# A change to a kernel

A Trainium2 kernel in raw Bass. Each change is traced through the code before it is run; then its result is given, and at the end why.

## The inputs

From the reference program:

~~~python
D_MODEL = 1024
BATCH = 1
SEQ = 256
DEPTH = 2
HEAD_DIM = 64
MIX_WIDTH = D_MODEL
FOX_HEADS = MIX_WIDTH // (2 * HEAD_DIM)
DSA_HEADS = MIX_WIDTH // (2 * HEAD_DIM)
MOBA_HEADS = MIX_WIDTH // HEAD_DIM
FOX_W = FOX_HEADS * HEAD_DIM
DSA_W = DSA_HEADS * HEAD_DIM
MOBA_W = MOBA_HEADS * HEAD_DIM
ROT_DIM = HEAD_DIM // 4
ROPE_THETA = 500000.0
Q_BLOCK = 128
IDX_HEADS = 8
IDX_DIM = 64
DSA_TOPK = 256
MOBA_BLOCK = 256
MOBA_TOPK = 3
MOBA_Q_CHUNK = 64
MEM_TOKENS = 256
MEM_HEADS = 4
MEM_HEAD_DIM = 64
MEM_W = MEM_HEADS * MEM_HEAD_DIM
D_FF = 2816
RMS_EPS = 1e-6
EVEN_SPLITS = (FOX_W, FOX_W, FOX_W, FOX_HEADS,
               DSA_W, DSA_W, DSA_W,
               IDX_HEADS * IDX_DIM, IDX_DIM, IDX_HEADS)
EVEN_IN = sum(EVEN_SPLITS)
EVEN_OFFSETS = tuple(sum(EVEN_SPLITS[:i + 1]) for i in range(len(EVEN_SPLITS) - 1))
kernel_name = 'hybrid_fox_dsa_moba_macaron'
~~~

The reference program's inputs, by name, type and shape:

~~~text
x: float32 [1, 256, 1024]
mem: float32 [1, 256, 1024]
ffn1_norm: float32 [2, 1024]
ffn1_w_in: float32 [2, 1024, 5632]
ffn1_w_out: float32 [2, 2816, 1024]
mix_norm: float32 [2, 1024]
even_w_in: float32 [1, 1024, 3664]
even_b_forget: float32 [1, 8]
fox_q_norm: float32 [1, 64]
fox_k_norm: float32 [1, 64]
dsa_q_norm: float32 [1, 64]
dsa_k_norm: float32 [1, 64]
odd_w_in: float32 [1, 1024, 3072]
moba_q_norm: float32 [1, 64]
moba_k_norm: float32 [1, 64]
mix_w_out: float32 [2, 1024, 1024]
mem_norm_x: float32 [2, 1024]
mem_norm_m: float32 [2, 1024]
mem_wq: float32 [2, 1024, 256]
mem_wkv: float32 [2, 1024, 512]
mem_q_norm: float32 [2, 64]
mem_k_norm: float32 [2, 64]
mem_wo: float32 [2, 256, 1024]
ffn2_norm: float32 [2, 1024]
ffn2_w_in: float32 [2, 1024, 5632]
ffn2_w_out: float32 [2, 2816, 1024]
~~~

## The kernel

This version passes the check below. Parts that the changes do not touch are left out, as marked.

~~~python
from contextlib import ExitStack
import numpy as np
import concourse.bass as bass
from concourse import mybir
ALU = mybir.AluOpType
ACT = mybir.ActivationFunctionType
F32 = mybir.dt.float32
F32R = mybir.dt.float32r
BF16 = mybir.dt.bfloat16
AX = mybir.AxisListType
P = 128
D = 1024
T = 2
SEQ = T * P
KC = D // P
FF = 2816
FJ = FF // P
HD = 64
ROT = HD // 4
HALF = ROT // 2
DEPTH = 2
UNIT = 1024
RAW = 6
AHEAD = 4
ROUND = 12
TOPK = min(256, SEQ // 4)
IDX_HEADS = 8
FOX_HEADS = 8
# ... lines 29 to 32 left out
EPS = 1e-6
SMALL = HD + FOX_HEADS + IDX_HEADS
C_ID, C_TRI, C_ONE, C_NEG, C_COS, C_SIN, C_HALF, C_END = 0, 128, 256, 384, 512, 528, 544, 560
HEAD_GAINS = ["fox_q", "fox_k", "dsa_q", "dsa_k", "moba_q", "moba_k", "mem_q0", "mem_k0", "mem_q1", "mem_k1"]
# ... lines 37 to 44 left out
def blocks_of(l):
    if l == 0:
        w = FOX_HEADS * HD
        fq, fk, fv, _, dq, dk, dv, iq, _ = np.cumsum([0, w, w, w, FOX_HEADS, w, w, w, IDX_HEADS * HD])
        return [("iq", iq), ("small", None), ("fq", fq), ("fk", fk), ("fv", fv), ("dq", dq), ("dk", dk), ("dv", dv)]
    return [("q0", 0), ("k0", 1024), ("v0", 2048), ("q1", 512), ("k1", 1536), ("v1", 2560)]
def unit_list():
    units, start = [], {}
    def add(name, l, more):
# ... lines 54 to 67 left out
def build(nc, x, mem, stream, gain_cols, gain_rows, consts, picks, out):
# ... lines 69 to 71 left out
    def sb(name, shape, dt=F32):
        return ctx.enter_context(nc.sbuf_tensor(name, shape, dt))
    def sem(name):
        return ctx.enter_context(nc.semaphore(name))
# ... lines 76 to 79 left out
    memh = sb("memh", [P, T, D])
    t_hi = sb("t_hi", [P, KC, SEQ], F32R)
    t_lo = sb("t_lo", [P, KC, SEQ], F32R)
# ... lines 83 to 88 left out
    heads_raw = sb("heads_raw", [P, T, 512])
    squares = sb("squares", [P, T, 512])
    rope_tmp = sb("rope_tmp", [P, 4, T, 8, HALF])
    qk_t = sb("qk_t", [P, 16, SEQ])
    idx_t = sb("idx_t", [P, 5, SEQ])
    v_tok = sb("v_tok", [P, T, 1024])
    mem_kt = sb("mem_kt", [P, 2, SEQ])
    mem_v = sb("mem_v", [P, T, 256])
    probs = sb("probs", [P, 2, 2, 512])
    probs_t = sb("probs_t", [P, 2, 2, 512])
    small = sb("small", [P, T, 2 * IDX_HEADS])
    forget = sb("forget", [P, 6, T, FOX_HEADS])
    cum = sb("cum", [CUM_ROWS, SEQ], F32R)
    neg_cum = sb("neg_cum", [CUM_ROWS, SEQ], F32R)
    pick = sb("pick", [CUM_ROWS, FOX_HEADS, SEQ], F32R)
    relu_d = sb("relu_d", [P, 2, 384])
    score = sb("score", [P, 384])
    top8 = sb("top8", [P, T, 8])
    sel_mask = sb("sel_mask", [P, 384], BF16)
    ctab = sb("ctab", [P, C_END])
    id_bf = sb("id_bf", [P, P], BF16)
    neg_bf = sb("neg_bf", [P, P], BF16)
    gcols = sb("gcols", [P, 10 * KC + len(HEAD_GAINS)])
    rot = sb("rot", [P, len(ROTATED), 4, T, HALF])
    grows = sb("grows", [P, ROW_END])
# ... lines 114 to 119 stand in the diff
    row_max = sb("row_max", [P, 2, 4])
    row_sum = sb("row_sum", [P, 2, 4])
# ... lines 122 to 136 stand in the diff
    unit_used = sem("unit_used")
    x_landed = [sem(f"x_landed{t}") for t in range(T)]
    mem_landed, tables_landed, rows_landed = sem("mem_landed"), sem("tables_landed"), sem("rows_landed")
    picks_landed = sem("picks_landed")
    masks_ready = sem("masks_ready")
# ... lines 142 to 149 stand in the diff
    tile_done, tile_taken = sem("tile_done"), sem("tile_taken")
    hms_ready, hrs_ready = sem("hms_ready"), sem("hrs_ready")
    heads_ready = sem("heads_ready")
    heads_tr, heads_stored = sem("heads_tr"), sem("heads_stored")
    dots_done, relu_done, score_done = sem("dots_done"), sem("relu_done"), sem("score_done")
    abs_ready, ln_ready, log_ready = sem("abs_ready"), sem("ln_ready"), sem("log_ready")
    cum_done, cum_stored = sem("cum_done"), sem("cum_stored")
    sel_ready = sem("sel_ready")
    s_done, max_done, exp_done, prob_done = sem("s_done"), sem("max_done"), sem("exp_done"), sem("prob_done")
    ptr_done, pt_stored, pv_done = sem("ptr_done"), sem("pt_stored"), sem("pv_done")
    ohi_done, olo_done = sem("ohi_done"), sem("olo_done")
    act_chain, dve_chain = sem("act_chain"), sem("dve_chain")
    out_stored = sem("out_stored")
    ident = ctab[:, C_ID:C_ID + P]
    tri_ones = ctab[:, C_TRI:C_ONE + P]
# ... lines 165 to 167 left out
    halves = ctab[:, C_HALF:C_HALF + 16].rearrange("p (t n) -> p t n", t=T)
    head_gain = {n: gcols[:, 10 * KC + i:10 * KC + i + 1] for i, n in enumerate(HEAD_GAINS)}
    b_forget = grows[:, ROT * len(ROTATED):ROW_END]
    PROJ = []
    def block(phase, l, first, name, n_units, ncols, **kw):
        b = dict(phase=phase, l=l, first=first, name=name, n_units=n_units, ncols=ncols, i=len(PROJ),
                 nh=0, gain=None, rope=False, scale=False, dst=[], v=None, bank=2 if name == "small" else 0)
# ... lines 175 to 177 left out
    for l in range(DEPTH):
        u = start["proj", l]
        for name, _ in blocks_of(l):
# ... lines 181 to 187 left out
            else:
# ... lines 189 to 191 left out
                kw = dict(nh=8, gain=f"{kind}_{part}", rope=kind != "fox", scale=part == "q",
                          dst=[qk_t[:, at:at + 2], qk_t[:, at + 2:at + 4]])
# ... lines 194 to 199 left out
    BLOCK = {(b["name"], b["l"]): b for b in PROJ}
    for b in PROJ:
        before = [c for c in PROJ[:b["i"]] if c["l"] == b["l"] and c["bank"] == b["bank"]]
        b["before"] = before[-1]["i"] if before and b["name"] != "memq" else None
    NORM = {(name, l): 4 * l + i for l in range(DEPTH) for i, name in enumerate(("ffn1", "proj", "memq", "ffn2"))}
    ROWS_NORM = sorted(NORM, key=NORM.get)
    ROWS_NORM.insert(2, "mem")
    ROWS_NORM = {name: n for n, name in enumerate(ROWS_NORM)}
# ... lines 208 to 229 left out
    def mixing(l):
        items = []
# ... lines 232 to 268 left out
        else:
# ... lines 270 to 272 left out
            for i in range(4):
                units("q0", i)
            for i in range(4):
                units("k0", i, *([("turn", block_named("q0"))] if i == 2 else []))
            units("v0", 0)
            units("v0", 1)
            units("v0", 2, ("turn", block_named("k0")), step[0])
# ... lines 280 to 286 left out
            units("k1", 2, ("turn", block_named("q1")))
            units("k1", 3)
            units("v1", 0)
            units("v1", 1)
            units("v1", 2, ("turn", block_named("k1")), step[4])
            units("v1", 3)
        units("memkv", 0, step[5])
        units("memkv", 1, step[6])
        units("memkv", 2, step[7])
        units("memkv", 3)
        for k in range(KC):
            items.append(("out", "mixout", l, k))
            if k in (1, 3):
                items.append(step[8 + k // 2])
        return spread(items)
    def crossing(l):
        ns = pairs_in["mem", l]
        step = [attend(ns, s) for s in range(4)]
        items = [("unit", BLOCK["memq", l], 0), ("unit", BLOCK["memq", l], 1), ("turn", BLOCK["memkv", l])]
        if l == 0:
            items += [("mem_turn", i, 1, acc[2:4]) for i in range(4)]
        items += [("mean", BLOCK["memq", l]), ("scale", BLOCK["memq", l]), ("turn", BLOCK["memq", l])]
        return items + [step[0], step[1], step[2], ("out", "memo", l, 0), step[3], ("out", "memo", l, 1)]
    def spread(items):
        got, due = [], []
        for item in items:
            got.append(item)
            if item[0] in ("unit", "out"):
                got.extend(due)
                due = []
            if last_of(item) and item[1]["nh"]:
                b = item[1]
                due = ([("mean", b), ("scale", b)] if b["gain"] else []) + ([("rotate", b)] if b["rope"] else [])
                got.append(due.pop(0))
        assert not due
        return got
    ORDER = {("mix", l): mixing(l) for l in range(DEPTH)} | {("cross", l): crossing(l) for l in range(DEPTH)}
    STAGES = [(name, l) for l in range(DEPTH) for name in ("mix", "cross")]
    BEFORE, pv, turns, quarters = {}, 0, 0, 0
    for stage in STAGES:
        for i, item in enumerate(ORDER[stage]):
            BEFORE[stage, i] = dict(pv=pv, turns=turns, quarters=quarters)
            pv += item[0] == "heads" and item[3] is not None
            turns += item[0] == "turn"
            quarters += item[0] == "mem_turn"
    LOOPS, PER = (FJ - 2) // 4, 4
    assert LOOPS * PER == FJ - 2 and 3 * PER == ROUND and ROUND % RAW == 0 and ROUND % AHEAD == 0
    def up_units(u0, j):
        return u0 + 2 if j == 0 else u0 + 3 * j + 1
    blk = ctx.enter_context(nc.Block())
    @blk.sync
    def _(sp):
        def load(u, slot):
            sp.dma_start(raw[:, slot, :], stream[bass.ds(u, 1)].rearrange("a p f -> p (a f)")).then_inc(raw_landed[slot], 16)
        for t in range(T):
            sp.dma_start(h[:, t], x.rearrange("o (t p) d -> p (o t) d", p=P)[:, t]).then_inc(x_landed[t], 16)
        sp.dma_start(ctab[:], consts).then_inc(tables_landed, 16)
        sp.dma_start(gcols[:], gain_cols).then_inc(tables_landed, 16)
        for u in range(RAW):
            load(u, u)
        sp.dma_start(grows[:], gain_rows.broadcast_to([P, ROW_END])).then_inc(rows_landed, 16)
        sp.dma_start(pick_f32, picks.rearrange("p (n s) -> p n s", n=FOX_HEADS)).then_inc(picks_landed, 16)
        sp.dma_start(memh[:], mem.rearrange("o (t p) d -> p (o t) d", p=P)).then_inc(mem_landed, 16)
# ... lines 350 to 353 left out
        for u in range(N_UNITS // RAW * RAW, N_UNITS):
            sp.wait_ge(lo_ready, u - RAW + 1)
            load(u, u % RAW)
        for t in range(T):
            sp.wait_ge(h_ready, 4 * (4 * DEPTH - 1) + 2 * t + 2)
            sp.dma_start(out.rearrange("o (t p) d -> p (o t) d", p=P)[:, t], h[:, t]).then_inc(out_stored, 16)
        sp.wait_ge(out_stored, 16 * T)
    @blk.gpsimd
    def _(pool):
# ... lines 363 to 369 stand in the diff
            nc.gpsimd.tensor_tensor(head_rs[:, :, 0:n], head_ms[:, :, 0:n], halves[:, :, 0:n],
                                    ALU.pow).then_inc(hrs_ready, 1)
        def stage(name, l):
            for item in ORDER[name, l]:
                if item[0] == "mem_rows":
                    norm("mem")
                if item[0] == "mean":
                    heads(item[1])
        for l in range(DEPTH):
            norm(("ffn1", l))
            norm(("proj", l))
            stage("mix", l)
            norm(("memq", l))
            stage("cross", l)
            norm(("ffn2", l))
    @blk.scalar
    def _(act):
        def hi(u, it=0):
            act.wait_ge(raw_landed[u % RAW], it * (16 * ROUND // RAW) + 16 * (u // RAW + 1))
            if u >= AHEAD:
                act.wait_ge(unit_used, it * ROUND + (u - AHEAD + 1))
            nc.scalar.activation(w_hi[:, u % AHEAD, :], raw[:, u % RAW, :], ACT.Copy).then_inc(hi_ready, 1)
# ... lines 392 to 429 stand in the diff
                for i in range(PER):
                    u = u0 + 2 + 3 * i
                    ghi(i, it)
                    hi(u + AHEAD, it)
                    hi(u + 1 + AHEAD, it)
                    silu(i + 1, it)
                    hi(u + 2 + AHEAD, it)
            for j in range(FJ - 2 - PER, FJ - 2):
                u = u0 + 2 + 3 * j
                ghi(j)
                ahead(u)
                ahead(u + 1)
                silu(j + 1)
                ahead(u + 2)
            j = FJ - 2
            u = u0 + 2 + 3 * j
            ghi(j)
            ahead(u)
            ahead(u + 1)
            silu(j + 1)
            ghi(j + 1)
            ahead(u + 2)
            ahead(u + 3)
        def take(b):
            q, w = b["q"], b["nh"] * HD
            for t in range(T):
                if t == 0:
                    act.wait_ge(tile_done, b["i"] + 1)
                else:
                    act.wait_ge(unit_used, b["first"] + b["n_units"])
# ... lines 460 to 476 stand in the diff
                nc.scalar.activation(forget[:, 2], forget[:, 1], ACT.Exp, scale=-1.0).then_inc(act_chain, 1)
                act.wait_ge(act_chain, 1)
                nc.scalar.activation(forget[:, 3], forget[:, 2], ACT.Ln, bias=1.0).then_inc(ln_ready, 1)
        def store(b):
            act.wait_ge(heads_tr, b["q"] + 1)
            for i, dst in enumerate(b["dst"]):
                n = dst.shape[1]
                last = nc.scalar.activation(dst, tr[i][:, 0:n * SEQ].rearrange("p (a s) -> p a s", a=n), ACT.Copy,
                                            scale=head_gain[b["gain"]] if b["gain"] else 1.0)
            last.then_inc(heads_stored, 1)
        def mem_turn(i, l, banks, before):
            act.wait_ge(mem_tr, before + 1)
            if l:
                act.wait_ge(unit_used, start["memkv", l - 1] + 4)
            for c in (2 * i, 2 * i + 1):
                last = nc.scalar.activation(m_hi[:, c, :], banks[i % 2][:, (c % 2) * SEQ:(c % 2 + 1) * SEQ], ACT.Copy,
                                            scale=gcols[:, l * KC + c:l * KC + c + 1])
            last.then_inc(mhi_ready, 1)
        def index(i):
# ... lines 496 to 498 left out
            nc.scalar.activation(relu_d[:, i % 2, :], acc[2 + i % 2][:, 0:384], ACT.Relu,
                                 scale=HD ** -0.5).then_inc(relu_done, 1)
        def heads(a, b, c):
            if a is not None:
# ... lines 503 to 505 left out
                for e in range(2):
                    for t, c0, w in qtiles(a):
                        i = 2 * e + t
                        last = nc.scalar.activation(
                            probs[:, a % 2, e, c0:c0 + w], PAIRS[a]["s"][e][:, c0:c0 + w], ACT.Exp,
                            bias=row_max[:, a % 2, i:i + 1], accum_out=row_sum[:, a % 2, i:i + 1])
                last.then_inc(exp_done, 1)
            if b is not None:
# ... lines 514 to 516 left out
                for e in range(2):
                    last = nc.scalar.activation(probs_t[:, b % 2, e, 0:cols(b)], up[e][:, 0:cols(b)], ACT.Copy)
                last.then_inc(pt_stored, 1)
            if c is not None:
                act.wait_ge(pv_done, c + 1)
                nc.scalar.activation(o_hi[:, PAIRS[c]["o"], :], tr[c % 2][:, 0:SEQ], ACT.Copy).then_inc(ohi_done, 1)
        def stage(name, l):
            for n, item in enumerate(ORDER[name, l]):
                kind, *args = item
                if kind == "unit":
                    if last_of(item):
                        take(args[0])
                    ahead(args[0]["first"] + args[1])
                elif kind == "take":
                    take(*args)
# ... lines 532 to 539 stand in the diff
                    index(*args)
                elif kind == "heads":
                    heads(*args)
                elif kind == "out":
                    phase, l, k = args
                    ahead(start[phase, l] + k)
        hi(0)
        hi(1)
        norm("ffn1", 0)
        for u in range(2, AHEAD):
            hi(u)
        ffn("ffn1", 0)
        for l in range(DEPTH):
            if l:
                norm("ffn1", l)
                ffn("ffn1", l)
            norm("proj", l)
            stage("mix", l)
            norm("memq", l)
            stage("cross", l)
            norm("ffn2", l)
            ffn("ffn2", l)
    @blk.vector
    def _(dve):
        done = [0]
        def then(ins):
            done[0] += 1
            ins.then_inc(dve_chain, 1)
            dve.wait_ge(dve_chain, done[0])
        def lo(u, it=0):
            dve.wait_ge(hi_ready, it * ROUND + (u + 1))
            nc.vector.tensor_tensor(w_lo[:, u % AHEAD, :], raw[:, u % RAW, :], w_hi[:, u % AHEAD, :].bitcast(F32),
                                    ALU.subtract).then_inc(lo_ready, 1)
# ... lines 573 to 617 stand in the diff
                for i in range(PER):
# ... lines 619 to 624 stand in the diff
            for j in range(FJ - 2 - PER, FJ - 2):
# ... lines 626 to 631 stand in the diff
            j = FJ - 2
# ... lines 633 to 644 stand in the diff
            return heads_raw[:, :, 0:b["nh"] * HD].rearrange("p t (n d) -> p t n d", n=b["nh"])
        def mean(b):
            dve.wait_ge(tile_taken, T * (b["i"] + 1))
            n = b["nh"]
            sq = squares[:, :, 0:n * HD].rearrange("p t (n d) -> p t n d", n=n)
            then(nc.vector.tensor_reduce(head_ss[:, :, 0:n], sq, AX.X, ALU.add))
            nc.vector.tensor_scalar(head_ms[:, :, 0:n], head_ss[:, :, 0:n], 1.0 / HD, EPS, ALU.mult,
                                    ALU.add).then_inc(hms_ready, 1)
        def scale(b):
            n, hr = b["nh"], heads_of(b)
            dve.wait_ge(hrs_ready, sum(bool(c["gain"]) for c in PROJ[:b["i"]]) + 1)
            rs = head_rs[:, :, 0:n]
            if b["scale"]:
                then(nc.vector.tensor_scalar(rs, rs, HD ** -0.5, None, ALU.mult))
            last = nc.vector.tensor_tensor(hr, hr, rs.unsqueeze(3).broadcast_to([P, T, n, HD]), ALU.mult)
            if b["rope"]:
                then(last)
            else:
                last.then_inc(heads_ready, 1)
        def rotation_tables():
            for i, name in enumerate(ROTATED):
                for half in range(2):
                    row = grows[:, ROT * i + HALF * half:ROT * i + HALF * (half + 1)]
                    row = row.unsqueeze(1).broadcast_to([P, T, HALF])
# ... lines 669 to 671 left out
        def rotate(b):
# ... lines 673 to 686 left out
            nc.vector.tensor_tensor(x2, t3, t4, ALU.add).then_inc(heads_ready, 1)
        def forget_gates():
# ... lines 689 to 695 left out
            nc.vector.scalar_tensor_tensor(forget[:, 5], forget[:, 0], 0.0, forget[:, 3], ALU.min,
                                           ALU.subtract).then_inc(log_ready, 1)
        def cumulated():
# ... lines 699 to 703 left out
            nc.vector.scalar_tensor_tensor(neg_cum[lo_rows], sums, -1.0, neg_cum[0:FOX_HEADS].bitcast(F32), ALU.mult,
                                           ALU.subtract).then_inc(cum_stored, 1)
# ... lines 706 to 712 left out
        def mem_turn(i, l, banks, before):
            dve.wait_ge(mhi_ready, before + 1)
# ... lines 715 to 735 left out
        def select(r):
# ... lines 737 to 742 left out
            if r == TOPK // 8 - 1:
                nc.vector.tensor_scalar(sel_mask[:], score[:], TAKEN, NEG, ALU.not_equal, ALU.mult).then_inc(sel_ready, 1)
        def heads_step(a, b, c):
# ... lines 746 to 759 left out
            if c is not None:
                dve.wait_ge(ohi_done, c + 1)
                o = PAIRS[c]["o"]
                nc.vector.tensor_tensor(o_lo[:, o, :], tr[c % 2][:, 0:SEQ], o_hi[:, o, :].bitcast(F32),
                                        ALU.subtract).then_inc(olo_done, 1)
        def normalise(a):
            dve.wait_ge(exp_done, a + 1)
            then(nc.vector.reciprocal(row_inv[:, a % 2, :], row_sum[:, a % 2, :]))
            for e in range(2):
                for t, c0, w in qtiles(a):
                    p = probs[:, a % 2, e, c0:c0 + w]
                    last = nc.vector.tensor_scalar(p, p, row_inv[:, a % 2, 2 * e + t:2 * e + t + 1], None, ALU.mult)
            last.then_inc(prob_done, 1)
        def stage(name, l):
            waiting = None
            for n, item in enumerate(ORDER[name, l]):
                kind, *args = item
                if kind in ("unit", "out") and waiting is not None:
                    normalise(waiting)
                    waiting = None
                if kind == "unit":
                    ahead(args[0]["first"] + args[1])
                elif kind == "take":
                    rotate(*args)
                    forget_gates()
                elif kind == "mean":
                    mean(*args)
                elif kind == "scale":
                    scale(*args)
# ... lines 789 to 796 stand in the diff
                elif kind == "mem_turn":
                    mem_turn(*args, BEFORE[(name, l), n]["quarters"])
                elif kind == "cum":
                    cumulated()
                elif kind == "index":
                    index(*args)
                elif kind == "select":
                    select(*args)
                elif kind == "heads":
                    a, b, c = args
                    if b is not None and waiting == b:
                        normalise(b)
                    heads_step(a, b, c)
# ... lines 810 to 816 stand in the diff
        for u in range(2, AHEAD):
            lo(u)
        ffn("ffn1", 0)
        for l in range(DEPTH):
            if l:
                norm("ffn1", l)
# ... lines 823 to 832 stand in the diff
    def _(pe):
        mm = nc.tensor.matmul
        def split(u, it=0):
            pe.wait_ge(lo_ready, it * ROUND + (u + 1))
            return w_hi[:, u % AHEAD, :], w_lo[:, u % AHEAD, :]
        def products(dst, s_hi, s_lo, m_hi, m_lo, start, stop):
            mm(dst, s_hi, m_hi, start=start, stop=False)
# ... lines 840 to 855 stand in the diff
                a, b = s_hi[:, t * P:(t + 1) * P], s_lo[:, t * P:(t + 1) * P]
                for c in range(2):
                    mm(acc[2 * t + c][:, :], a, hi[:, 512 * c:512 * (c + 1)], start=first, stop=False)
                for c in range(2):
# ... lines 860 to 880 stand in the diff
            chunk(0, u0)
            for i in range(PER):
                u = u0 + 2 + 3 * i
                chunk(i + 1, u)
                out_of(i, u + 2, first=i == 0)
# ... lines 886 to 892 stand in the diff
            u = u0 + 2 + 3 * j
            chunk(j + 1, u)
            out_of(j, u + 2)
            out_of(j + 1, u + 3, final=True)
        def chunk_in_loop(j, u, it, f):
            for half in range(2):
                hi, lo = split(u + half, it)
                dst = up[j % 2][:, half * SEQ:(half + 1) * SEQ]
                for k in range(KC):
# ... lines 902 to 908 stand in the diff
            if b["name"] == "memkv":
# ... lines 910 to 927 stand in the diff
                pe.wait_ge(heads_stored, b["q"])
            if before["pv"]:
                pe.wait_ge(olo_done, before["pv"])
            for pair in range(b["nh"] // 2):
                for t in range(T):
                    at = (pair % 2) * SEQ + t * P
                    last = nc.tensor.transpose(tr[pair // 2][:, at:at + P], heads_raw[:, t, pair * P:(pair + 1) * P], ident)
# ... lines 935 to 942 stand in the diff
                for t in range(T):
                    at = (c % 2) * SEQ + t * P
                    last = nc.tensor.transpose(banks[i % 2][:, at:at + P], memh[:, t, c * P:(c + 1) * P], ident)
            last.then_inc(mem_tr, 1)
        def cumulate():
            pe.wait_ge(log_ready, 1)
            pe.wait_ge(mlo_ready, 4)
            dst = up[0][0:FOX_HEADS, :]
            mm(dst[:, 0:SEQ], forget[:, 5, 0], tri_ones, start=True, stop=False)
            mm(dst[:, P:SEQ], forget[:, 5, 1], tri_ones[:, 0:P], start=False, stop=True).then_inc(cum_done, 1)
        def index(i):
            if i == 0:
                pe.wait_ge(heads_stored, BLOCK["small", 0]["q"] + 1)
                pe.wait_ge(tile_taken, T * (BLOCK["small", 0]["i"] + 1))
            if i >= 2:
                pe.wait_ge(relu_done, i - 1)
            e = slice(HD * (i % 2), HD * (i % 2 + 1))
            for t, c0, w in ((0, 0, 128), (1, 128, 256)):
                last = mm(acc[2 + i % 2][:, c0:c0 + w], idx_t[e, i // 2, t * P:(t + 1) * P], idx_t[e, 4, 0:w],
                          start=True, stop=True)
            last.then_inc(dots_done, 1)
        def scores(a, before):
            pair, kind = PAIRS[a], PAIRS[a]["kind"]
            pe.wait_ge(heads_stored, before["turns"])
# ... lines 967 to 975 left out
            if kind == "mem":
                pe.wait_ge(mlo_ready, before["quarters"])
            for e in range(2):
                rows = slice(HD * e, HD * (e + 1))
                for t, c0, w in qtiles(a):
                    s = pair["s"][e]
                    dst, diag = s[:, c0:c0 + w], s[:, c0 + w - P:c0 + w]
# ... lines 983 to 994 left out
        def heads(a, b, c, before):
# ... lines 996 to 1008 left out
            if c is not None:
                pe.wait_ge(pt_stored, c + 1)
                pe.wait_ge(tile_taken, T * (values_of(c) + 1))
                pe.wait_ge(heads_stored, before["turns"])
# ... lines 1013 to 1015 left out
                for e in range(2):
                    rows = slice(HD * e, HD * (e + 1))
# ... lines 1018 to 1026 left out
        def out_unit(phase, l, k):
            first = pairs_in[("fox" if l == 0 else "moba") if phase == "mixout" else "mem", l][0]
            pe.wait_ge(olo_done, first + k + 1)
            if k == 0 and phase == "mixout":
                pe.wait_ge(tile_taken, T * (BLOCK["memkv", l]["i"] + 1))
                pe.wait_ge(exp_done, pairs_in["mem", l][0])
            down(start[phase, l] + k, o_hi[:, k, :], o_lo[:, k, :], k == 0, k == (KC if phase == "mixout" else 2) - 1)
        def stage(name, l):
            for n, item in enumerate(ORDER[name, l]):
                kind, *args = item
                before = BEFORE[(name, l), n]
# ... lines 1038 to 1061 left out
def lay_out(a):
    def rows(w):
        return w.reshape(KC, P, -1).transpose(1, 0, 2)
    def ffn(which, l):
        w_in, w_out = a[which + "_w_in"][l], a[which + "_w_out"][l]
        up = w_in.reshape(KC, P, 2, FJ, P).transpose(2, 3, 1, 0, 4).reshape(2, FJ, P, UNIT)
# ... lines 1068 to 1071 left out
        for which in ("ffn1", "ffn2"):
# ... lines 1073 to 1079 left out
        for name, c0 in blocks_of(l):
# ... lines 1081 to 1123 left out
def kernel(**inputs):
# ... lines 1125 to 1131 left out
    for name, v in lay_out(a).items():
        v = _np.ascontiguousarray(v)
        arrays[f"in_{name}_dram"] = v
        args.append(nc.dram_tensor(f"in_{name}_dram", v.shape, _mybir.dt.from_np(v.dtype), kind="ExternalInput").ap())
    args.append(nc.dram_tensor("out_0_dram", (1, SEQ, D), F32, kind="ExternalOutput").ap())
# ... lines 1137 to 1139 left out
~~~

## The check

Each version is built for the chip and then run in the instruction-level simulator with its race detector on. The run must end, and the outputs must be finite and agree with the reference within bounds. A version can fail by a data race, a semaphore race, a deadlock, NaN or inf, wrong values, a read of memory that it has not written, or a refusal by the build. The simulator fills memory that was never written with NaN and refuses most reads of bytes that still belong to an earlier tile.

## Change 1, to the kernel above

~~~diff
--- before.py
+++ after.py
@@ -114,6 +114,9 @@
     tok_ss = sb("tok_ss", [P, T])
     tok_ms = sb("tok_ms", [P, T])
     tok_rs = sb("tok_rs", [P, T])
+    mem_ss = sb("mem_ss", [P, T])
+    mem_ms = sb("mem_ms", [P, T])
+    mem_rs = sb("mem_rs", [P, T])
     head_ss = sb("head_ss", [P, T, 8])
     head_ms = sb("head_ms", [P, T, 8])
     head_rs = sb("head_rs", [P, T, 8])
@@ -122,15 +125,19 @@
     row_inv = sb("row_inv", [P, 2, 4])
     g_act = probs[:, 0, 0].rearrange("p (a s) -> p a s", a=2)
     g_f32 = probs[:, 1, 0].rearrange("p (a s) -> p a s", a=2)
-    nrm = qk_t[:, 0:8, :].rearrange("p (t c) s -> p t (c s)", t=T)
+    ab = probs_t[:, :, 0]
+    tok_scale = probs_t[:, 0, 1, 0:SEQ]
+    diag = probs_t[:, 1, 1, 0:SEQ]
+    staged = qk_t[:, 0:8, :].rearrange("p (g a) s -> p g (a s)", g=4).rearrange("p g (c s) -> p g c s", s=P)
     mem_qt = idx_t[:, 0:2, :]
     pick_f32 = v_tok[0:CUM_ROWS].rearrange("p t d -> p (t d)").rearrange("p (n s) -> p n s", n=FOX_HEADS)
     acc = [ctx.enter_context(nc.psum_tensor(f"acc{i}", [P, 512], F32)) for i in range(4)]
     up = [ctx.enter_context(nc.psum_tensor(f"up{i}", [P, 512], F32)) for i in range(2)]
     tr = [ctx.enter_context(nc.psum_tensor(f"tr{i}", [P, 512], F32)) for i in range(2)]
-    def turned(phase, c):
-        banks = acc if "ffn" in phase else tr + up
-        return banks[c % 4][:, (c // 4) * SEQ:(c // 4 + 1) * SEQ]
+    turned = [bank[:].rearrange("p (c s) -> p c s", s=P) for bank in tr + acc[2:4]]
+    def group(ap, g):
+        t, c = g // 2, 4 * (g % 2)
+        return ap[:, c:c + 4, t * P:(t + 1) * P]
     raw_landed = [sem(f"raw_landed{i}") for i in range(RAW)]
     hi_ready = sem("hi_ready")
     lo_ready = sem("lo_ready")
@@ -142,8 +149,12 @@
     mem_tr, mhi_ready, mlo_ready = sem("mem_tr"), sem("mhi_ready"), sem("mlo_ready")
     ss_act, ms_ready, rs_ready = sem("ss_act"), sem("ms_ready"), sem("rs_ready")
     scaled_act, scaled_dve = sem("scaled_act"), sem("scaled_dve")
+    tile_summed = sem("tile_summed")
     norm_tr = sem("norm_tr")
+    staged_act, staged_dve = sem("staged_act"), sem("staged_dve")
     thi_ready, tlo_ready = sem("thi_ready"), sem("tlo_ready")
+    diag_ready, scale_done, scale_ready = sem("diag_ready"), sem("scale_done"), sem("scale_ready")
+    ab_ready = sem("ab_ready")
     silu_done, gate_done = sem("silu_done"), sem("gate_done")
     ghi_done, glo_done = sem("ghi_done"), sem("glo_done")
     h_ready = sem("h_ready")
@@ -363,7 +374,8 @@
         pool.wait_ge(tables_landed, 32)
         def norm(name):
             pool.wait_ge(ms_ready, ROWS_NORM[name] + 1)
-            nc.gpsimd.tensor_tensor(tok_rs[:], tok_ms[:], halves[:, 0, 0:T], ALU.pow).then_inc(rs_ready, 1)
+            ms, rs = (mem_ms, mem_rs) if name == "mem" else (tok_ms, tok_rs)
+            nc.gpsimd.tensor_tensor(rs[:], ms[:], halves[:, 0, 0:T], ALU.pow).then_inc(rs_ready, 1)
         def heads(b):
             pool.wait_ge(hms_ready, sum(bool(c["gain"]) for c in PROJ[:b["i"]]) + 1)
             n = b["nh"]
@@ -392,38 +404,53 @@
         def ahead(u):
             if u + AHEAD < N_UNITS:
                 hi(u + AHEAD)
-        def rows(name, src, dst, junk):
-            n = ROWS_NORM[name]
-            nc.scalar.activation(junk, src[:, 0, :], ACT.Square, accum_out=tok_ss[:, 0:1]).then_inc(ss_act, 1)
+        def mem_rows():
+            n = ROWS_NORM["mem"]
+            act.wait_ge(mem_landed, 16)
+            nc.scalar.activation(probs[:, 0].rearrange("p e s -> p (e s)"), memh[:, 0, :], ACT.Square,
+                                 accum_out=mem_ss[:, 0:1]).then_inc(ss_act, 1)
             act.wait_ge(rs_ready, n + 1)
-            nc.scalar.activation(dst[:, 0, :], src[:, 0, :], ACT.Copy, scale=tok_rs[:, 0:1]).then_inc(scaled_act, 1)
+            nc.scalar.activation(memh[:, 0, :], memh[:, 0, :], ACT.Copy, scale=mem_rs[:, 0:1]).then_inc(scaled_act, 1)
         def norm(phase, l):
             n = NORM[phase, l]
+            gains = gcols[:, (n + 2) * KC:(n + 3) * KC]
+            def stage_group(g):
+                act.wait_ge(norm_tr, 4 * n + g + 1)
+                for c in range(4):
+                    k = 4 * (g % 2) + c
+                    last = nc.scalar.activation(staged[:, g, c], turned[g][:, c], ACT.Copy, scale=gains[:, k:k + 1])
+                last.then_inc(staged_act, 1)
+            def hi_group(g):
+                if g % 2 == 0:
+                    act.wait_ge(staged_dve, 2 * n + g // 2 + 1)
+                else:
+                    act.wait_ge(staged_act, 2 * n + g // 2 + 1)
+                nc.scalar.activation(group(t_hi, g), staged[:, g], ACT.Copy).then_inc(thi_ready, 1)
+            stage_group(1)
+            if n:
+                act.wait_ge(unit_used, start[phase, l])
+            hi_group(0)
+            hi_group(1)
             if n == 0:
                 act.wait_ge(x_landed[0], 16)
             else:
                 act.wait_ge(h_ready, 4 * (n - 1) + 2)
-                act.wait_ge(norm_tr, 4 * n)
-            rows((phase, l), h, nrm, nrm[:, 0, :])
-            if n == 0:
-                act.wait_ge(tables_landed, 32)
-            else:
-                act.wait_ge(unit_used, start[phase, l])
-            for c in range(KC):
-                act.wait_ge(norm_tr, 4 * n + c % 4 + 1)
-                if c >= 4:
-                    act.wait_ge(tlo_ready, KC * n + c - 3)
-                nc.scalar.activation(t_hi[:, c, :], turned(phase, c), ACT.Copy,
-                                     scale=gcols[:, (n + 2) * KC + c:(n + 2) * KC + c + 1]).then_inc(thi_ready, 1)
+            nc.scalar.activation(squares[:].rearrange("p t d -> p (t d)"), h[:, 0, :], ACT.Square,
+                                 accum_out=tok_ss[:, 0:1]).then_inc(ss_act, 1)
+            stage_group(3)
+            hi_group(2)
+            hi_group(3)
         def ffn(phase, l):
             f, u0 = FFN[phase, l], start[phase, l]
             def silu(j, it=0):
-                act.wait_ge(unit_used, it * ROUND + up_units(u0, j))
-                nc.scalar.activation(g_act[:, j % 2, :], up[j % 2][:, 0:SEQ], ACT.Silu).then_inc(silu_done, 1)
+                act.wait_ge(ab_ready, it * PER + (FJ * f + j + 1))
+                nc.scalar.activation(g_act[:, j % 2, :], ab[:, j % 2, 0:SEQ], ACT.Silu).then_inc(silu_done, 1)
             def ghi(j, it=0):
                 act.wait_ge(gate_done, it * PER + (FJ * f + j + 1))
                 nc.scalar.activation(g_hi[:, j % 2, :], g_f32[:, j % 2, :], ACT.Copy).then_inc(ghi_done, 1)
             ahead(u0)
+            act.wait_ge(scale_done, f + 1)
+            nc.scalar.activation(tok_scale, tr[0][:, 0:SEQ], ACT.Copy).then_inc(scale_ready, 1)
             ahead(u0 + 1)
             silu(0)
             with act.Fori(0, LOOPS - 1) as it:
@@ -460,17 +487,21 @@
                 if w and q and t == 0:
                     act.wait_ge(heads_tr, q)
                 ps = acc[b["bank"] + t]
+                rs = 1.0
+                if b["name"] != "memkv":
+                    rs = tok_rs[:, t:t + 1]
+                    act.wait_ge(rs_ready, ROWS_NORM["memq" if b["name"] == "memq" else "proj", b["l"]] + 1)
                 if b["gain"]:
-                    nc.scalar.activation(squares[:, t, 0:w], ps[:, 0:w], ACT.Square)
+                    nc.scalar.activation(squares[:, t, 0:w], ps[:, 0:w], ACT.Square, scale=rs)
                 if b["name"] == "small":
-                    nc.scalar.activation(heads_raw[:, t, 0:HD], ps[:, 0:HD], ACT.Copy)
-                    nc.scalar.activation(heads_raw[:, t, HD:2 * HD], ps[:, 0:HD], ACT.Copy)
-                    last = nc.scalar.activation(small[:, t, :], ps[:, HD:SMALL], ACT.Copy)
+                    nc.scalar.activation(heads_raw[:, t, 0:HD], ps[:, 0:HD], ACT.Copy, scale=rs)
+                    nc.scalar.activation(heads_raw[:, t, HD:2 * HD], ps[:, 0:HD], ACT.Copy, scale=rs)
+                    last = nc.scalar.activation(small[:, t, :], ps[:, HD:SMALL], ACT.Copy, scale=rs)
                 elif w:
-                    last = nc.scalar.activation(heads_raw[:, t, 0:w], ps[:, 0:w], ACT.Copy)
+                    last = nc.scalar.activation(heads_raw[:, t, 0:w], ps[:, 0:w], ACT.Copy, scale=rs)
                 if b["v"]:
                     dst, c0, n = b["v"]
-                    last = nc.scalar.activation(dst[:, t, :], ps[:, c0:c0 + n], ACT.Copy)
+                    last = nc.scalar.activation(dst[:, t, :], ps[:, c0:c0 + n], ACT.Copy, scale=rs)
                 last.then_inc(tile_taken, 1)
             if b["name"] == "small":
                 act.wait_ge(abs_ready, 1)
@@ -532,8 +563,7 @@
                 elif kind == "turn":
                     store(*args)
                 elif kind == "mem_rows":
-                    act.wait_ge(mem_landed, 16)
-                    rows("mem", memh, memh, probs[:, 0].rearrange("p e s -> p (e s)"))
+                    mem_rows()
                 elif kind == "mem_turn":
                     mem_turn(*args, BEFORE[(name, l), n]["quarters"])
                 elif kind == "index":
@@ -573,45 +603,73 @@
         def ahead(u):
             if u + AHEAD < N_UNITS:
                 lo(u + AHEAD)
-        def rows(name, src, dst, junk):
-            n = ROWS_NORM[name]
-            then(nc.vector.scalar_tensor_tensor(junk, src[:, 1, :], 1.0, src[:, 1, :], ALU.mult, ALU.mult,
-                                                accum_out=tok_ss[:, 1:2]))
-            dve.wait_ge(ss_act, n + 1)
-            nc.vector.tensor_scalar(tok_ms[:], tok_ss[:], 1.0 / D, EPS, ALU.mult, ALU.add).then_inc(ms_ready, 1)
-            dve.wait_ge(rs_ready, n + 1)
-            nc.vector.tensor_scalar(dst[:, 1, :], src[:, 1, :], tok_rs[:, 1:2], None, ALU.mult).then_inc(scaled_dve, 1)
+        def square_sums(name, src, junk, ss, ms):
+            then(nc.vector.scalar_tensor_tensor(junk, src, 1.0, src, ALU.mult, ALU.mult, accum_out=ss[:, 1:2]))
+            dve.wait_ge(ss_act, ROWS_NORM[name] + 1)
+            nc.vector.tensor_scalar(ms[:], ss[:], 1.0 / D, EPS, ALU.mult, ALU.add).then_inc(ms_ready, 1)
+        def mem_rows():
+            dve.wait_ge(mem_landed, 16)
+            square_sums("mem", memh[:, 1, :], probs[:, 1].rearrange("p e s -> p (e s)"), mem_ss, mem_ms)
+            dve.wait_ge(rs_ready, ROWS_NORM["mem"] + 1)
+            nc.vector.tensor_scalar(memh[:, 1, :], memh[:, 1, :], mem_rs[:, 1:2], None, ALU.mult).then_inc(scaled_dve, 1)
+        def residual(n, upto, scale):
+            for t in range(T):
+                if t == 0:
+                    dve.wait_ge(tile_summed, n)
+                else:
+                    dve.wait_ge(unit_used, upto)
+                for c in range(2):
+                    half = h[:, t, 512 * c:512 * (c + 1)]
+                    nc.vector.scalar_tensor_tensor(half, acc[2 * t + c][:, :], scale, half, ALU.mult,
+                                                   ALU.add).then_inc(h_ready, 1)
         def norm(phase, l):
             n = NORM[phase, l]
+            gains = gcols[:, (n + 2) * KC:(n + 3) * KC]
+            def stage_group(g):
+                dve.wait_ge(norm_tr, 4 * n + g + 1)
+                k = 4 * (g % 2)
+                nc.vector.tensor_tensor(staged[:, g], turned[g], gains[:, k:k + 4].unsqueeze(2).broadcast_to([P, 4, P]),
+                                        ALU.mult).then_inc(staged_dve, 1)
+            def lo_group(g):
+                dve.wait_ge(thi_ready, 4 * n + g + 1)
+                nc.vector.tensor_tensor(group(t_lo, g), staged[:, g], group(t_hi, g).bitcast(F32),
+                                        ALU.subtract).then_inc(tlo_ready, 1)
+            stage_group(0)
+            lo_group(0)
+            stage_group(2)
+            lo_group(1)
+            if n:
+                ahead(start[phase, l] - 1)
+            lo_group(2)
+            lo_group(3)
             if n == 0:
                 dve.wait_ge(x_landed[1], 16)
             else:
                 dve.wait_ge(h_ready, 4 * n)
-                dve.wait_ge(norm_tr, 4 * n)
-            rows((phase, l), h, nrm, nrm[:, 1, :])
-            for c in range(KC):
-                dve.wait_ge(thi_ready, KC * n + c + 1)
-                nc.vector.scalar_tensor_tensor(
-                    t_lo[:, c, :], turned(phase, c), gcols[:, (n + 2) * KC + c:(n + 2) * KC + c + 1],
-                    t_hi[:, c, :].bitcast(F32), ALU.mult, ALU.subtract).then_inc(tlo_ready, 1)
-        def residual(upto, scale):
-            dve.wait_ge(unit_used, upto)
-            for t in range(T):
-                for c in range(2):
-                    half = h[:, t, 512 * c:512 * (c + 1)]
-                    nc.vector.scalar_tensor_tensor(half, acc[2 * t + c][:, :], scale, half, ALU.mult,
-                                                   ALU.add).then_inc(h_ready, 1)
+            square_sums((phase, l), h[:, 1, :], heads_raw[:].rearrange("p t d -> p (t d)"), tok_ss, tok_ms)
+            if "ffn" in phase:
+                dve.wait_ge(rs_ready, ROWS_NORM[phase, l] + 1)
+                for t in range(T):
+                    last = nc.vector.tensor_scalar(diag[:, t * P:(t + 1) * P], ident, tok_rs[:, t:t + 1], None, ALU.mult)
+                last.then_inc(diag_ready, 1)
         def ffn(phase, l):
             f, u0 = FFN[phase, l], start[phase, l]
+            def over_rms(j, it=0):
+                dve.wait_ge(unit_used, it * ROUND + up_units(u0, j))
+                nc.vector.tensor_tensor(ab[:, j % 2].rearrange("p (a s) -> p a s", a=2),
+                                        up[j % 2][:].rearrange("p (a s) -> p a s", a=2),
+                                        tok_scale.unsqueeze(1).broadcast_to([P, 2, SEQ]), ALU.mult).then_inc(ab_ready, 1)
             def gate(j, it=0):
                 dve.wait_ge(silu_done, it * PER + (FJ * f + j + 1))
-                nc.vector.tensor_tensor(g_f32[:, j % 2, :], up[j % 2][:, SEQ:2 * SEQ], g_act[:, j % 2, :],
+                nc.vector.tensor_tensor(g_f32[:, j % 2, :], ab[:, j % 2, SEQ:2 * SEQ], g_act[:, j % 2, :],
                                         ALU.mult).then_inc(gate_done, 1)
             def glo(j, it=0):
                 dve.wait_ge(ghi_done, it * PER + (FJ * f + j + 1))
                 nc.vector.tensor_tensor(g_lo[:, j % 2, :], g_f32[:, j % 2, :], g_hi[:, j % 2, :].bitcast(F32),
                                         ALU.subtract).then_inc(glo_done, 1)
             ahead(u0)
+            dve.wait_ge(scale_ready, f + 1)
+            over_rms(0)
             ahead(u0 + 1)
             gate(0)
             with dve.Fori(0, LOOPS - 1) as it:
@@ -619,6 +677,7 @@
                     u = u0 + 2 + 3 * i
                     glo(i, it)
                     lo(u + AHEAD, it)
+                    over_rms(i + 1, it)
                     lo(u + 1 + AHEAD, it)
                     gate(i + 1, it)
                     lo(u + 2 + AHEAD, it)
@@ -626,6 +685,7 @@
                 u = u0 + 2 + 3 * j
                 glo(j)
                 ahead(u)
+                over_rms(j + 1)
                 ahead(u + 1)
                 gate(j + 1)
                 ahead(u + 2)
@@ -633,12 +693,12 @@
             u = u0 + 2 + 3 * j
             glo(j)
             ahead(u)
+            over_rms(j + 1)
             ahead(u + 1)
             gate(j + 1)
             glo(j + 1)
             ahead(u + 2)
-            ahead(u + 3)
-            residual(u + 4, 0.5)
+            residual(NORM[phase, l] + 1, u + 4, 0.5)
         def heads_of(b, taken=False):
             if taken:
                 dve.wait_ge(tile_taken, T * (b["i"] + 1))
@@ -789,8 +849,7 @@
                 elif kind == "rotate":
                     rotate(*args)
                 elif kind == "mem_rows":
-                    dve.wait_ge(mem_landed, 16)
-                    rows("mem", memh, memh, probs[:, 1].rearrange("p e s -> p (e s)"))
+                    mem_rows()
                     masks()
                     dve.wait_ge(rows_landed, 16)
                     rotation_tables()
@@ -810,7 +869,8 @@
                     waiting = a
                 elif kind == "out":
                     phase, l, k = args
-                    ahead(start[phase, l] + k)
+                    if item != ORDER[name, l][-1]:
+                        ahead(start[phase, l] + k)
         lo(0)
         lo(1)
         norm("ffn1", 0)
@@ -823,10 +883,10 @@
                 ffn("ffn1", l)
             norm("proj", l)
             stage("mix", l)
-            residual(start["mixout", l] + KC, 1.0)
+            residual(NORM["memq", l], start["mixout", l] + KC, 1.0)
             norm("memq", l)
             stage("cross", l)
-            residual(start["memo", l] + 2, 1.0)
+            residual(NORM["ffn2", l], start["memo", l] + 2, 1.0)
             norm("ffn2", l)
             ffn("ffn2", l)
     @blk.tensor
@@ -840,16 +900,22 @@
             mm(dst, s_hi, m_lo, start=False, stop=False)
             return mm(dst, s_lo, m_hi, start=False, stop=stop)
         def norm(phase, l):
-            n = ROWS_NORM[phase, l]
+            n = NORM[phase, l]
             if n == 0:
                 pe.wait_ge(tables_landed, 32)
-            pe.wait_ge(scaled_dve, n + 1)
-            pe.wait_ge(scaled_act, n + 1)
-            for c in range(4):
-                for c in (c, c + 4):
-                    for t in range(T):
-                        last = nc.tensor.transpose(turned(phase, c)[:, t * P:(t + 1) * P], nrm[:, t, c * P:(c + 1) * P], ident)
+            for g in range(4):
+                t = g // 2
+                if n == 0:
+                    pe.wait_ge(x_landed[t], 16)
+                else:
+                    pe.wait_ge(h_ready, 4 * (n - 1) + g + 1)
+                for c in range(4):
+                    k = 4 * (g % 2) + c
+                    last = nc.tensor.transpose(turned[g][:, c], h[:, t, k * P:(k + 1) * P], ident)
                 last.then_inc(norm_tr, 1)
+        def scale_rows(f):
+            pe.wait_ge(diag_ready, f + 1)
+            mm(tr[0][:, 0:SEQ], tri_ones[:, P:2 * P], diag, start=True, stop=True).then_inc(scale_done, 1)
         def down(u, s_hi, s_lo, first, final, it=0):
             hi, lo = split(u, it)
             for t in range(T):
@@ -860,21 +926,25 @@
                     mm(acc[2 * t + c][:, :], a, lo[:, 512 * c:512 * (c + 1)], start=False, stop=False)
                 for c in range(2):
                     last = mm(acc[2 * t + c][:, :], b, hi[:, 512 * c:512 * (c + 1)], start=False, stop=final)
+                if final and t == 0:
+                    last.then_inc(tile_summed, 1)
             last.then_inc(unit_used, 1)
         def ffn(phase, l):
             f, u0, n = FFN[phase, l], start[phase, l], NORM[phase, l]
             def chunk(j, u, it=0):
                 if j >= 2:
-                    pe.wait_ge(gate_done, it * PER + (FJ * f + j - 1))
+                    pe.wait_ge(ab_ready, it * PER + (FJ * f + j - 1))
                 for half in range(2):
                     hi, lo = split(u + half, it)
                     dst = up[j % 2][:, half * SEQ:(half + 1) * SEQ]
                     for k in range(KC):
-                        if j == 0 and half == 0:
-                            pe.wait_ge(tlo_ready, KC * n + k + 1)
+                        if j == 0 and half == 0 and k % 4 == 0:
+                            pe.wait_ge(tlo_ready, 4 * n + 3 + k // 4)
                         last = products(dst, hi[:, k * P:(k + 1) * P], lo[:, k * P:(k + 1) * P], t_hi[:, k, :],
                                         t_lo[:, k, :], k == 0, k == KC - 1)
                     last.then_inc(unit_used, 1)
+                    if j == 0 and half == 0:
+                        scale_rows(f)
             def out_of(j, u, it=0, first=False, final=False):
                 pe.wait_ge(glo_done, it * PER + (FJ * f + j + 1))
                 down(u, g_hi[:, j % 2, :], g_lo[:, j % 2, :], first, final, it)
@@ -886,7 +956,7 @@
             with pe.Fori(1, LOOPS) as it:
                 for i in range(PER):
                     u = u0 + 2 + 3 * i
-                    pe.wait_ge(gate_done, it * PER + (FJ * f + i))
+                    pe.wait_ge(ab_ready, it * PER + (FJ * f + i))
                     chunk_in_loop(i + 1, u, it, f)
                     out_of(i, u + 2, it)
             j = FJ - 2
@@ -902,7 +972,7 @@
                     last = products(dst, hi[:, k * P:(k + 1) * P], lo[:, k * P:(k + 1) * P], t_hi[:, k, :],
                                     t_lo[:, k, :], k == 0, k == KC - 1)
                 last.then_inc(unit_used, 1)
-        def block_unit(b, i):
+        def tile_unit(b, i, t):
             s_hi, s_lo = (m_hi, m_lo) if b["name"] == "memkv" else (t_hi, t_lo)
             per, w = KC // b["n_units"], b["ncols"]
             hi, lo = split(b["first"] + i)
@@ -910,18 +980,26 @@
                 pe.wait_ge(mlo_ready, 4 * (b["l"] + 1))
             elif b["before"] is None:
                 n = NORM["memq" if b["name"] == "memq" else "proj", b["l"]]
-                pe.wait_ge(tlo_ready, KC * n + per * (i + 1))
-            for t in range(T):
-                if i == 0 and b["before"] is not None:
-                    pe.wait_ge(tile_taken, T * b["before"] + t + 1)
-                dst = acc[b["bank"] + t][:, 0:w]
-                for kk in range(per):
-                    k = per * i + kk
-                    last = products(dst, s_hi[:, k, t * P:(t + 1) * P], s_lo[:, k, t * P:(t + 1) * P],
-                                    hi[:, kk * w:(kk + 1) * w], lo[:, kk * w:(kk + 1) * w], k == 0, k == KC - 1)
-                if t == 0 and i == b["n_units"] - 1:
-                    last.then_inc(tile_done, 1)
-            last.then_inc(unit_used, 1)
+                pe.wait_ge(tlo_ready, 4 * n + 2 * t + (per * (i + 1) - 1) // 4 + 1)
+            if i == 0 and b["before"] is not None:
+                pe.wait_ge(tile_taken, T * b["before"] + t + 1)
+            dst = acc[b["bank"] + t][:, 0:w]
+            for kk in range(per):
+                k = per * i + kk
+                last = products(dst, s_hi[:, k, t * P:(t + 1) * P], s_lo[:, k, t * P:(t + 1) * P],
+                                hi[:, kk * w:(kk + 1) * w], lo[:, kk * w:(kk + 1) * w], k == 0, k == KC - 1)
+            if t == 0 and i == b["n_units"] - 1:
+                last.then_inc(tile_done, 1)
+            if t == T - 1:
+                last.then_inc(unit_used, 1)
+        def block_unit(b, i):
+            if b["name"] not in ("iq", "q0", "memq") or i >= 2:
+                for t in range(T):
+                    tile_unit(b, i, t)
+            elif i == 0:
+                for t in range(T):
+                    tile_unit(b, 0, t)
+                    tile_unit(b, 1, t)
         def turn(b, before):
             pe.wait_ge(heads_ready, b["q"] + 1)
             if b["q"]:
@@ -935,8 +1013,8 @@
             last.then_inc(heads_tr, 1)
         def mem_turn(i, l, banks, before):
             if before == 0:
-                pe.wait_ge(scaled_act, ROWS_NORM["mem"] + 1)
-                pe.wait_ge(scaled_dve, ROWS_NORM["mem"] + 1)
+                pe.wait_ge(scaled_act, 1)
+                pe.wait_ge(scaled_dve, 1)
             if i >= 2:
                 pe.wait_ge(mlo_ready, before - 1)
             for c in (2 * i, 2 * i + 1):
~~~

### Trace

1. The diff, in order.
 - Adds `mem_ss`, `mem_ms`, `mem_rs`, a few bytes each.
 - Puts `ab`, `tok_scale`, `diag` in `probs_t`; `nrm` becomes `staged` in `qk_t[:, 0:8]`; `turned` becomes `tr + acc[2:4]`, one bank per group.
 - New semaphores `tile_summed`, `staged_*`, `diag_ready`, `scale_*`, `ab_ready`.
 - Pool picks mem or token statistics.
 - ACT: `mem_rows`; a `norm` by groups with a square into `squares`; silu from `ab`; `take` with `scale=rs`.
 - DVE: `square_sums` with junk in `heads_raw`, the new `residual`, `over_rms`, one `ahead` moved into `norm`.
 - PE: transposes raw `h`, `scale_rows`, `tile_summed`, `tile_unit`, `mem_turn` waits of 1.

2. Group counts. `norm_tr`, `thi_ready` and `tlo_ready` rise by 4 per norm. For n=1, ACT `stage_group(1)` waits `norm_tr` 6, `hi_group(0)` waits `staged_dve` 3 (DVE group 0 of norm 1), `hi_group(1)` waits `staged_act` 3, `hi_group(3)` waits `staged_act` 4. DVE `lo_group(g)` waits `thi_ready` 4+g+1. The last norm, n=7, gives `staged_dve` 15 and 16 in the same way. ACT's read of its own write is covered by a semaphore.

3. Could the two engines block each other? DVE goes stage 0, lo 0, stage 2, lo 1, `ahead`, lo 2, lo 3; ACT goes stage 1, hi 0, hi 1, square, stage 3, hi 2, hi 3. hi 0 needs DVE's first instruction, lo 1 needs hi 1, and hi 2 needs DVE's stage 2, which precedes lo 1. The moved `ahead(start-1)` needs `hi_ready` start+4, issued by ACT before its norm once `unit_used` reaches start. No cycle.

4. `residual`: finals of down give `tile_summed` 1 (ffn1), 2 (mixout), 3 (memo), 4 (ffn2); the calls pass NORM+1=1, NORM[memq]=2, NORM[ffn2]=3, 4. These match. For t=0 it reads `acc[0]`, `acc[1]` while PE writes `acc[2]`, `acc[3]`, which are other banks. The transpose into `acc[2]` waits `h_ready` 4(n-1)+3, the increment after `acc[2]` was read; `acc[3]` waits for the fourth. Closed by `pe.wait_ge(h_ready, 4 * (n - 1) + g + 1)`.

5. FFN path. `chunk(0)` waits `tlo_ready` 4n+3, then 4n+4, so all turned banks are read before `scale_rows` writes `tr[0]` and before down writes `acc[2]`. The ones block is `tri_ones[:, P:2*P]`, so ones.T @ diag gives tok_rs along columns on every partition. `over_rms` has one PSUM input and an SBUF one, as the Trainium skill's PSUM page demands for VectorE. Chunk j needs `ab_ready` of j-2: in the loop at it=1, i=0, j=5 and the wait is 4+22f, the count after chunk 3. In the last trip, it=4, i=3, j=20 and the wait is 19, after chunk 18. Rewriting `ab[j%2]` follows gate(j-2) on DVE, which had waited for silu(j-2). Closed.

6. `tile_unit`: memq has 256 columns, per=4. PE does (0,t0) at `tlo_ready` 4n+1, (1,t0) at 4n+2 with `tile_done`, (0,t1) at 4n+3 with `unit_used`, (1,t1) at 4n+4 with `unit_used`. Item i=1 then does nothing. `take` waits `tile_done` for t=0 and `unit_used` first+2 for t=1. For iq, per=2 gives 4n+1 for both early units on t=0, and its last unit waits 4n+4 before `small` writes `acc[2]`. Counts agree.

7. Statistics. `tok_rs` is rewritten by Pool after `ms_ready`, which follows `ss_act` of the next norm, issued by ACT after all its takes. `tok_ss` column 0 is rewritten after ACT has waited `rs_ready` in take, or `scale_done`. The memory rows have their own tiles, so they cannot overwrite `tok_rs` in the middle of mix. Closed.

8. Junk buffers. ACT's `squares`: its last reader is `mean` of memkv, ahead of that block's `scale`, ahead of DVE's mixout residual, whose `h_ready` ACT waits for. Fine. DVE's junk is `heads_raw[:].rearrange("p t d -> p (t d)")`, all 1024 columns. Is any block's head data alive in `heads_raw` when a norm runs?

9. Follow memkv. `mixing` ends with `units("memkv", 0..3)`, then the out items; `spread` adds `mean` and `scale` there. No turn of memkv is printed in mixing. `crossing` holds it: `items = [("unit", memq, 0), ("unit", memq, 1), ("turn", BLOCK["memkv", l])]`. So ACT takes the memory keys into `heads_raw` in mix, DVE scales them and raises `heads_ready`, and PE transposes them only in cross, after `norm("memq", l)`. The passing code guards exactly this life: the memq take waits `heads_tr` q before writing `heads_raw`.

10. The new DVE `norm("memq", 0)` runs between those two: `square_sums((phase, l), h[:, 1, :], heads_raw[:]..., tok_ss, tok_ms)`. It writes h squared over `heads_raw`, where the memory keys stand for PE's `nc.tensor.transpose(tr[pair // 2][...], heads_raw[:, t, pair * P:...], ident)`. Does anything order the two? DVE waits before the write: `norm_tr`, `thi_ready`, `hi_ready`, `h_ready`; none is raised after the memkv turn. PE waits before the turn: `tlo_ready` up to 4n+4 (raised by `lo_group(3)`, ahead of the junk write), `lo_ready` of the memq units (earlier still), `heads_ready` q+1 (raised in mix), `heads_stored`, `olo_done`. None follows the junk write. DVE's later `ahead` for cross feeds units that PE needs only after the turn.

11. So a read and a write of the same SBUF bytes have no edge either way. If DVE goes first, as its short path suggests, the memory keys in `mem_kt` are squares of h and the values are wrong too; if they overlap it is a mix. Partitions all coincide, and columns 0:256 of both tiles lie in the junk range. Was the old junk safe? It was `nrm` in `qk_t`, so the hazard is new.

12. Other norms: before ffn2 the memq turn is done and its store is consumed by scores; before proj nothing is live. Lines 232 to 268 and 280 to 286 are left out, but a turn of memkv there would double the printed one, against the `q` counts.

13. Weighing: counts, banks and loop waits close. The overwrite of `heads_raw` in `norm("memq", 0)` is unordered on every schedule and a race detector meets it at the first cross stage, before outputs are compared. The forecast is a data race, with wrong values as the second form.

Verdict before the run: it fails with a data race (chance of passing: 6 in 100).

### Result

The version failed with a data race.

~~~text
RaceCondition: Single-core race (core 0)
READ(heads_raw) without proper synchronization with prior op WRITE(heads_raw) which is DVE instruction #423, but this READ is only synchronized with DVE instructions through #422.
Prior Instruction I-2477 : DVE TensorScalarPtr wait:S[h_ready]>=8 out=[dt.float32@heads_raw_set:[[1024, 128], [1, 1024]], dt.float32@tok_ss_set+1:[[2, 128], [1, 1]]] in=[dt.float32@h_set+1024:[[2048, 128], [1, 1024]], 1, dt.float32@h_set+1024:[[2048, 128], [1, 1024]]] op0=AluOpType.mult reverse0=False op1=AluOpType.mult reverse1=False apply_transpose=False is_tensor_scalar_addr=False is_scalar_tensor_tensor=True is_tensor_tensor_scan=False negate_second_output=False  update:S[dve_chain]++1
Current Instruction I-5287 :  PE Matmult wait:S[olo_done]>=8 out=[dt.float32@tr0_set:[[512, 128], [1, 128]]] in=[dt.float32@ctab_set:[[560, 128], [1, 128]], dt.float32@heads_raw_set:[[1024, 128], [1, 128]]] start_tensor_calc=True stop_tensor_calc=True is_transpose=True tile_size=(128, 128) tile_position=(0, 0) 
~~~

## Trying a fix

Steps 8 to 11 found this fault. DVE #423, I-2477, waiting `h_ready` 8, is the `square_sums` of `norm("memq", 0)`; PE I-5287 is the first memkv transpose, covered only through #422. The junk can leave `heads_raw`; columns already spent by `staged` serve.

~~~diff
--- before.py
+++ after.py
@@ -647,5 +647,5 @@
             else:
                 dve.wait_ge(h_ready, 4 * n)
-            square_sums((phase, l), h[:, 1, :], heads_raw[:].rearrange("p t d -> p (t d)"), tok_ss, tok_ms)
+            square_sums((phase, l), h[:, 1, :], qk_t[:, 0:4].rearrange("p a s -> p (a s)"), tok_ss, tok_ms)
             if "ffn" in phase:
                 dve.wait_ge(rs_ready, ROWS_NORM[phase, l] + 1)
~~~

`qk_t[:, 0:4]` holds 1024 columns, groups 0 and 1 of `staged`. `lo_group(3)` waits for `thi_ready` 4n+4, after ACT's last read of them, and DVE's own reads come earlier. The next `store` needs `heads_ready`, raised after the junk; the next norm needs `h_ready`. All norms share the line, and no space is added. The main risk is a fault behind this race, in later banks, counts or values. Chance of passing: 84 in 100.

The patched version failed with a data race.

~~~text
RaceCondition: Single-core race (core 0)
WRITE(qk_t) without proper synchronization with prior op READ(qk_t) which is DVE instruction #6, but this WRITE is only synchronized with DVE instructions through #5.
Prior Instruction I-1839 : DVE TensorTensor wait:S[thi_ready]>=2 out=[dt.float32r@t_lo_set+1024:[[2048, 128], [256, 4], [1, 128]]] in=[dt.float32@qk_t_set+512:[[4096, 128], [1, 512]], dt.float32@t_hi_set+1024:[[2048, 128], [256, 4], [1, 128]]] op=AluOpType.subtract  update:S[tlo_ready]++1
[cut]
~~~

### A second try, on top of the first

The `heads_raw` race no longer shows, but the first patch fell short: its junk write needed an edge after DVE's own reads. The message is cut before the writer. Counting DVE instructions gives `lo(0)`, `lo(1)`, stage 0, lo 0, stage 2, lo 1, so #6 is `lo_group(1)` of norm 0, waiting `thi_ready` 2 and reading `qk_t` from column 512. The overlapping write is most likely the junk of `square_sums` over columns 0 to 1023. `thi_ready` 4 covers ACT's reads and, through `hi_group(2)` and its wait for `staged_dve` 2, DVE only through stage 2, which is #5. Issue order alone does not satisfy the detector. `lo_group` raises `tlo_ready` four times a norm, so DVE has to wait for 4n+4 before the junk. That covers both reads and leaves no increment of this norm uncounted.

~~~diff
--- before.py
+++ after.py
@@ -647,4 +647,5 @@
             else:
                 dve.wait_ge(h_ready, 4 * n)
+            dve.wait_ge(tlo_ready, 4 * n + 4)
             square_sums((phase, l), h[:, 1, :], qk_t[:, 0:4].rearrange("p a s -> p (a s)"), tok_ss, tok_ms)
             if "ffn" in phase:
~~~

DVE has issued all four `lo_group` instructions before the wait, and they depend on nothing later, so it cannot deadlock. It orders groups 0 and 1 before the overwrite in every norm. The junk itself is followed by a `dve_chain` wait, so DVE's next staging is ordered after it. Later increments of `tlo_ready` come after this wait. What remains is a fault later in the kernel that both races stopped the run from reaching. Chance of passing: 86 in 100.

The patched version passed the check.

The run confirms that a race-free place for the junk is enough, with no second fault behind it; the patched version was not run on a chip. The patch cures the `heads_raw` race and keeps all of the change. The wait for `tlo_ready` 4n+4 also covers groups 2 and 3, whose columns the junk does not touch; 4n+2 would cover groups 0 and 1, so the second try's "has to wait for 4n+4" is too strict. That narrower wait was not run.

The first try's "The next `store` needs `heads_ready`, raised after the junk" is false for `norm("memq", l)`. The next store there is that of memkv, whose `heads_ready` was raised in mix, before the junk. It does no harm if that store writes `mem_kt` and not `qk_t`, as step 11 takes it; the lines that set its destination are left out.

## Why change 1 failed

The Trainium skill's architecture page gives the deciding rule: engines run in parallel, and unsynchronised access to the same memory is a real hazard. Before change 1 the junk was `nrm`, in `qk_t`, so the late memkv turn was harmless. A chip would be harmed by the first race: `mem_kt` could receive squares of h (not run).

The second fault came with the first patch. The detector does not take issue order on DVE as the end of an earlier read by a DVE compute instruction, so a DVE overwrite of those bytes needs a wait that comes after the end of the read, such as one on a semaphore that the read raises, or an explicit drain of DVE. The printed message does not show the writer; that it was the junk write is inferred, and the pass with one wait added right before that write bears it out. Whether a chip could be harmed by that second pair was not shown.

The trace in hindsight. The forecast was right. Steps 8 to 10 decided it: `heads_raw` as junk, the turn in `crossing`, and no edge between them.

Step 1 is false in "one `ahead` moved into `norm`": two sites lose one, `ahead(u + 3)` in DVE's `ffn` and the last "out" item of each stage.

Step 8's "its last reader is `mean` of memkv" holds for the memq norm only; before ffn2 the last reader is `mean` of memq, also ahead of the residual.

Step 12 rested partly on left-out lines, in ruling out a second memkv turn. Step 11's "as its short path suggests" was a guess at timing, which stays open for a chip. The patched version passed with the semaphore counts of steps 2 to 6 unchanged, which agrees with those counts.

To carry over. When a change gives a throw-away output a new buffer, list every value still to be read from that buffer, also across stage boundaries, and find the semaphore wait, or the chain of them, that orders its last reader, on another engine or on the same one, before the new write. Then do the same for the next write to the buffer after the new one.
